# A change to a kernel

A Trainium2 kernel in Tile for eight cores. Each change is traced through the code before it is run; then its result is given, and at the end why.

## The inputs

From the reference program:

~~~python
D_MODEL = 1024
BATCH = 1
SEQ = 512
DEPTH = 2
GRID_W = 64
CTX_LEN = 256
EPS = 1e-6
N_REC = (DEPTH + 1) // 2
N_ATT = DEPTH // 2
A_HEADS = 4
A_KEY = 128
A_VAL = D_MODEL // (2 * A_HEADS)
A_QK = A_HEADS * A_KEY
A_V = A_HEADS * A_VAL
B_HEADS = 4
B_VAL = D_MODEL // (2 * B_HEADS)
B_KEY = B_VAL // 2
B_QK = B_HEADS * B_KEY
B_V = B_HEADS * B_VAL
B_GATE_RANK = 16
GLA_GATE_NORM = 16.0
LA_CHUNK = 32
REC_WIDTHS = (A_QK, A_QK, A_QK, A_V, A_V, B_QK, B_QK, B_V, B_GATE_RANK, B_GATE_RANK, B_V)
REC_IN = sum(REC_WIDTHS)
REC_OUT = A_V + B_V
C_HEAD_DIM = 64
C_HEADS = D_MODEL // C_HEAD_DIM
C_KV_HEADS = 4
C_Q = C_HEADS * C_HEAD_DIM
C_KV = C_KV_HEADS * C_HEAD_DIM
WINDOW = 128
ATT_BLOCK = 128
ROPE_BASE = 10000.0
FFN_HIDDEN = -(-(8 * D_MODEL) // (3 * 256)) * 256
kernel_name = 'hybrid_hgrn2_gla_swa_dit_block'
_drawn_inputs = setup_float32
def setup_float32(seed: int = 0) -> dict:
    key = jax.random.key(0)
    ks = jax.random.split(key, 19)
    def nrm(k, shape, fan_in, gain=1.0):
        return jax.random.normal(k, shape, jnp.float32) * (gain * fan_in ** -0.5)
    return {
        'x': jax.random.normal(ks[0], (BATCH, SEQ, D_MODEL), jnp.float32),
        'c': jax.random.normal(ks[1], (BATCH, D_MODEL), jnp.float32),
        'ctx': jax.random.normal(ks[2], (BATCH, CTX_LEN, D_MODEL), jnp.float32),
        'c_ctx': jax.random.normal(ks[3], (D_MODEL,), jnp.float32),
        'ada_w': nrm(ks[4], (DEPTH, D_MODEL, 6 * D_MODEL), D_MODEL, 0.5),
        'ada_b': 0.02 * jax.random.normal(ks[5], (DEPTH, 6 * D_MODEL), jnp.float32),
        'norm_g': 1.0 + 0.05 * jax.random.normal(ks[6], (DEPTH, 4, D_MODEL), jnp.float32),
        'rec_w_in': nrm(ks[7], (N_REC, D_MODEL, REC_IN), D_MODEL),
        'rec_w_out': nrm(ks[8], (N_REC, REC_OUT, D_MODEL), REC_OUT),
        'rec_lb_logits': 0.5 * jax.random.normal(ks[9], (N_REC + 1, 2, A_QK), jnp.float32),
        'rec_w_g2': nrm(ks[10], (N_REC, 2, B_GATE_RANK, B_QK), B_GATE_RANK),
        'rec_b_g2': 0.1 * jax.random.normal(ks[11], (N_REC, 2, B_QK), jnp.float32),
        'rec_gn_a': 1.0 + 0.05 * jax.random.normal(ks[12], (N_REC, A_VAL), jnp.float32),
        'rec_gn_b': 1.0 + 0.05 * jax.random.normal(ks[13], (N_REC, B_VAL), jnp.float32),
        'att_w_qkv': nrm(ks[14], (N_ATT, D_MODEL, C_Q + 2 * C_KV), D_MODEL),
        'att_w_o': nrm(ks[15], (N_ATT, C_Q, D_MODEL), C_Q),
        'att_sink': 0.5 * jax.random.normal(ks[16], (N_ATT, C_HEADS), jnp.float32),
        'ffn_w_in': nrm(ks[17], (DEPTH, D_MODEL, 2 * FFN_HIDDEN), D_MODEL),
        'ffn_w_out': nrm(ks[18], (DEPTH, FFN_HIDDEN, D_MODEL), FFN_HIDDEN),
    }
def setup_float32(seed=0):
    import zlib
    import numpy as np
    out = dict(_drawn_inputs(seed))
    spreads = {}
    factors = {'rec_lb_logits': 6.447,
     'rec_b_g2': 5.602,
     'rec_gn_a': 5.418,
     'rec_gn_b': 5.057,
     'att_sink': 8.0}
    for name, (base, spread) in spreads.items():
        noise = np.random.default_rng([zlib.crc32(name.encode()), seed]).standard_normal(out[name].shape)
        drawn = base * np.exp(spread * noise) if base else spread * noise
        out[name] = __import__('jax').numpy.asarray(drawn.astype(out[name].dtype))
    for name, factor in factors.items():
        out[name] = (out[name] * factor).astype(out[name].dtype)
    return out
def setup_inputs():
    return {k: jnp.asarray(v).astype(jnp.bfloat16) for k, v in setup_float32(0).items()}
~~~

## The kernel

This version passes the check below. Parts that the changes do not touch are left out, as marked.

~~~python
import numpy as np
import ml_dtypes
import concourse.bass as bass
from concourse import mybir
BF = mybir.dt.bfloat16
F32 = mybir.dt.float32
U16 = mybir.dt.uint16
A = mybir.AluOpType
AF = mybir.ActivationFunctionType
AX = mybir.AxisListType
G8 = [list(range(8))]
DBG = None
EPS = 1e-6
ALL = ("core_a", "core_b", "hbm")
PAIR = ("core_a", "core_b")
def input_shard_spec():
    return {
        "rec_lb_logits": (None, "hbm", PAIR),
        "rec_w_g2": (None, "hbm", None, PAIR),
        "rec_b_g2": (None, "hbm", PAIR),
        "ffn_w_out": (None, ALL, None),
    }
def bf(a):
    return np.ascontiguousarray(a).astype(ml_dtypes.bfloat16)
def make_consts():
# ... lines 26 to 28 left out
    sel = np.zeros((128, 64), np.float32)
# ... lines 30 to 38 left out
    c["cmask"] = np.ascontiguousarray(np.tile(m, (1, 6)))
# ... lines 40 to 56 left out
    add = np.where(ok, 0.0, -1e30).astype(np.float32)
# ... lines 58 to 76 left out
def kernel(tc, ins, outs):
    nc = tc.nc
    out = outs[0]
    pid = nc.partition_id()
# ... lines 81 to 83 left out
    ds = bass.ds
    def dbg(name, ap, dt=F32):
        if DBG is None or not isinstance(DBG, dict):
            return
        t = nc.dram_tensor("dbg_" + name, list(ap.shape), dt)
        nc.gpsimd.dma_start(out=t[:], in_=ap)
        DBG[name] = "dbg_" + name
    with tc.sbuf_pool(name="w", bufs=1) as wp, \
# ... lines 92 to 94 left out
        mix = tc.sbuf_pool(name="mix", bufs=1)
        mp = mix.__enter__()
        sp = mp
        def lnexp():
            nc.scalar.preload_act_table_set("natural_log_exp_and_others")
        def b2():
            return p2.tile([128, 2, 512], F32, name="b2")
        def b1():
            return p1.tile([128, 512], F32, name="b1")
        def keep(rhs, n):
            ps = b1()
            for _ in range(n):
                nc.tensor.matmul(ps[:, 0:rhs.shape[-1]], lhsT=ident, rhs=rhs, start=True, stop=True)
        def hold(dst, src):
            nc.gpsimd.tensor_copy(dst, src)
        def nodep(i, group):
            tc.declare_no_dep(i.ins, group=group, reason="the slots written are distinct")
        def b2h():
            return p2.tile([128, 2, 1024], BF, name="b2h", tag="b2")
        def b1h():
            return p1.tile([128, 1024], BF, name="b1h", tag="b1")
        ld = nc.sync.dma_start
        lnexp()
        smc = sp.tile([16, 128], BF, name="smc")
        ld(out=smc[0:8, :], in_=ins["c"][0, :].rearrange("(a b) -> a b", a=8))
        ld(out=smc[8:16, :], in_=ins["c_ctx"][:].rearrange("(a b) -> a b", a=8))
        cs = wp.tile([128, 320], BF, name="cs")
        ld(out=cs[:], in_=cst["cst"][:, :])
        ident = cs[:, 0:128]
        sel = cs[:, 128:192]
        rot = cs[:, 192:320]
        gld = nc.gpsimd.dma_start
        W = ins["rec_w_in"]
        wlr = mp.tile([128, 8, 16], BF, name="wlr")
        ld(out=wlr[:], in_=W[0, :, ds(d * 16 + 3584, 16)].rearrange("(k p) c -> p k c", p=128))
        wg2 = mp.tile([16, 128], BF, name="wg2")
        gld(out=wg2[:, 0:64], in_=ins["rec_w_g2"][0, 0, :, :])
        gld(out=wg2[:, 64:128], in_=ins["rec_w_g2"][0, 0, :, :])
        ada = ins["ada_w"]
        adab = ins["ada_b"]
        aw0 = mp.tile([128, 8, 256], BF, name="aw0", tag="aw")
        ld(out=aw0[:], in_=ada[0, :, ds(pid * 256, 256)].rearrange("(k p) c -> p k c", p=128))
        ab0 = sp.tile([1, 256], BF, name="ab0")
        gld(out=ab0[:], in_=adab[0:1, ds(pid * 256, 256)])
        pb = wp.tile([128, 4], F32, name="pb")
        gld(out=pb[:], in_=cst["pb"][:, :])
        eps = pb[:, 3:4]
        sm = sp.tile([96, 128], BF, name="sm")
        nc.vector.memset(sm[:], 0.0)
        nc.scalar.dma_start(out=sm[0:64, :], in_=ins["norm_g"].rearrange("l n (a b) -> (l n a) b", b=128))
        perm = mp.tile([128, 128], BF, name="perm")
        ld(out=perm[:], in_=cst["perm"][ds(d, 1), :, :].rearrange("a p f -> (a p) f"))
# ... lines 147 to 151 left out
        xu = wp.tile([128, 2, 6144], BF, name="xu", tag="wqkv")
        x_sb = xu[:, 0, :].rearrange("p (t c) -> p t c", t=6)
        uT = xu[:, 1, :].rearrange("p (k t) -> p k t", k=8)
# ... lines 155 to 158 left out
        def wcol(name, off, n):
            t = mp.tile([128, 8, n], BF, name=name)
            ld(out=t[:], in_=W[0, :, ds(off, n)].rearrange("(k p) c -> p k c", p=128))
            return t
        def wsl(off, n):
            return W[0, :, ds(off, n)].rearrange("(k p) c -> p k c", p=128)
        xo = sp.tile([96, 1024], BF, name="xo")
        ld(out=xo[0:64, :], in_=ins["x"][0, ds(pid * 64, 64), :])
        ld(out=xo[64:96, :], in_=ins["ctx"][0, ds(pid * 32, 32), :])
        wz = wcol("wz", d * 512 + hh * 128 + 512, 128)
        wqk = mp.tile([128, 8, 128], BF, name="wqk")
        ld(out=wqk[:, :, 0:64], in_=wsl(hh * 64 + 2560, 64))
        ld(out=wqk[:, :, 64:128], in_=wsl(hh * 64 + 2816, 64))
        wq = wcol("wq", hh * 128, 128)
        wv = mp.tile([128, 8, 256], BF, name="wv")
        ld(out=wv[:, :, 0:128], in_=wsl(hh * 128 + 1536, 128))
        ld(out=wv[:, :, 128:256], in_=wsl(hh * 128 + 3072, 128))
        cmask = mp.tile([128, 768], U16, name="cmask")
        ld(out=cmask[:], in_=cst["cmask"][:, :])
        rst = mp.tile([128, 768], BF, name="rst")
        ld(out=rst[:], in_=cst["rst"][:, :])
        ab1 = sp.tile([1, 512], BF, name="ab1")
        ld(out=ab1[:], in_=adab[0:1, ds(pid * 512 + 2048, 512)])
        ab2 = wp.tile([1, 768], BF, name="ab2")
        ld(out=ab2[:], in_=adab[1:2, ds(pid * 768, 768)])
        aw1 = mp.tile([128, 8, 512], BF, name="aw1", tag="aw")
        ld(out=aw1[:], in_=ada[0, :, ds(pid * 512 + 2048, 512)].rearrange("(k p) c -> p k c", p=128))
        wg = wp.tile([128, 8, 1024], BF, name="wg", tag="wg")
        ld(out=wg[:, :, 0:512], in_=W[0, :, 2048:2560].rearrange("(k p) c -> p k c", p=128))
        ld(out=wg[:, :, 512:1024], in_=W[0, :, 3616:4128].rearrange("(k p) c -> p k c", p=128))
        rope = wp.tile([128, 2, 64], F32, name="rope")
        ld(out=rope[:], in_=cst["rope"][ds(pid, 1), :, :, :].rearrange("a p c t -> (a p) c t"))
        amask = wp.tile([128, 642], BF, name="amask")
        ld(out=amask[:], in_=cst["amask"][ds(pid, 1), :, :].rearrange("a p c -> (a p) c"))
        snk = wp.tile([128, 8], BF, name="snk")
        sk = ins["att_sink"][0, :].rearrange("(r e) -> e r", e=2)
        for e in range(2):
            ld(out=snk[e * 64:(e + 1) * 64, :], in_=sk[e:e + 1, :].to_broadcast([64, 8]))
        wout = wp.tile([128, 8, 1024], BF, name="wout", tag="wout")
        ld(out=wout[:], in_=ins["rec_w_out"][0].rearrange("(k p) c -> p k c", p=128))
        def ffn_load(l):
            wi = wp.tile([128, 8, 704], BF, name="wi%d" % l, tag="wi")
            fi = ins["ffn_w_in"]
            ld(out=wi[:, :, 0:352], in_=fi[l, :, ds(pid * 352, 352)].rearrange("(k p) c -> p k c", p=128))
            ld(out=wi[:, :, 352:704], in_=fi[l, :, ds(pid * 352 + 2816, 352)].rearrange("(k p) c -> p k c", p=128))
            return wi
        def ffn_load_out(l, mark=None):
            wo = wp.tile([128, 3, 1024], BF, name="wo%d" % l, tag="wo")
            if mark is not None:
                hold(wo[:, 0:3:2, 0:1], mark.unsqueeze(1).to_broadcast([128, 2, 1]))
            ld(out=wo[:, 0:2, :], in_=ins["ffn_w_out"][l, 0:256, :].rearrange("(k p) c -> p k c", p=128))
            ld(out=wo[0:96, 2, :], in_=ins["ffn_w_out"][l, 256:352, :])
            return wo
        ones = wp.tile([128, 128], BF, name="ones")
# ... lines 213 to 216 left out
        wlrT = mp.tile([16, 1024], BF, name="wlrT", tag="v")
# ... lines 218 to 221 left out
        wgl = mp.tile([128, 8, 128], BF, name="wgl", tag="EB")
# ... lines 223 to 225 left out
        e0 = sp.tile([128, 16], F32, name="e0")
        nc.scalar.activation(e0[:], smp[:, 0:16], AF.Exp, scale=-1.0)
        nc.vector.tensor_scalar(e0[:], e0[:], 1.0, None, A.add)
        nc.vector.reciprocal(e0[:], e0[:])
        s16 = wp.tile([128, 2, 8], BF, name="s16")
        nc.vector.tensor_tensor(s16[:].rearrange("p a b -> p (a b)"), smp[:, 0:16], e0[:], A.mult)
        def mods(parts):
            ps = b2()[:, 0, :]
            o = 0
            mo = wp.tile([128, 2 * sum(p[2] for p in parts)], F32, name="mo" + parts[0][3])
            views, sent = [], []
            for (aw, ab, n, name) in parts:
                for i in range(o, o + n):
                    c = i - o
                    for k in range(8):
                        nc.tensor.matmul(ps[:, 2 * i:2 * i + 2], lhsT=aw[:, k, c * 128:(c + 1) * 128], rhs=s16[:, :, k],
                                         start=(k == 0), stop=False)
                    nc.tensor.matmul(ps[:, 2 * i:2 * i + 2], lhsT=ab[0:1, c * 128:(c + 1) * 128], rhs=ones[0:1, 0:2],
                                     start=False, stop=True)
                al = wp.tile([128, 8, 2 * n], F32, name="ma" + name)
                sent.append((al, o, n))
                views.append(al[:].rearrange("p r (i v) -> p (r i) v", v=2))
                o += n
            nc.vector.tensor_copy(mo[:], ps[:, 0:2 * o])
            alls = [al[:] for (al, _, _) in sent]
            with tc.collective(replica_groups=G8, shared_outs=alls, sems=1) as cc:
                (sem,) = cc.sems
                inc = 0
                for (al, o, n) in sent:
                    inc = inc + cc.remote_dma_broadcast_einops(al[:], mo[:, 2 * o:2 * (o + n)], remote_sem=sem, repeat="R p f -> S p R f")
                cc.wait_inc(sem, inc, acquire=alls)
            return views
        def ng(l, n):
            return smt[:, (l * 4 + n) * 8:(l * 4 + n) * 8 + 8]
        def bc(ap, n):
            return ap.unsqueeze(2).to_broadcast([ap.shape[0], ap.shape[1], n])
        def gscale(sc, g, name, add1):
            t = wp.tile([128, 8, 2], F32, name=name)
            nc.vector.scalar_tensor_tensor(t[:], sc, 1.0 if add1 else 0.0, bc(g, 2), A.add, A.mult)
            return t
        def expand(src, name, n, pool=None, tag=None):
            t = (pool or wp).tile([128, 8, n], BF, name=name, tag="ex" + (tag or name))
            nc.gpsimd.tensor_copy(t[:, :, 0:64], src[:, :, 0:1].to_broadcast([128, 8, 64]))
            if n > 64:
                nc.gpsimd.tensor_copy(t[:, :, 64:96], src[:, :, 1:2].to_broadcast([128, 8, 32]))
            return t
        smp2 = b1h()
        nc.tensor.transpose(smp2[:, 0:96], sm[:], ident[0:96, 0:96])
        smt = wp.tile([128, 96], F32, name="smt")
        nc.scalar.copy(smt[:], smp2[:, 0:96])
        (m0a,) = mods([(aw0, ab0, 2, "0a")])
        nbg = wp.tile([128, 1], F32, name="nbg")
        nc.vector.tensor_scalar(nbg[:], smt[:, 84:85], -1.0, None, A.mult)
        B0 = m0a[:, 0:8, :]
        A0 = gscale(m0a[:, 8:16, :], ng(0, 0), "A0", True)
        keep(aw0[:, 0, :], 14)
        ss = sp.tile([128, 8], F32, name="ss")
        rs = sp.tile([128, 8], F32, name="rs")
        tl = [b2h(), b2h(), b2h(), b1h(), b1h()]
        up = [tl[k // 2][:, k % 2, :] if k < 6 else tl[k - 3] for k in range(8)]
        for g in range(3):
            t = 2 * g
            jk = sp.tile([128, 1024], BF, name="jk", tag="STA")
            nc.scalar.activation(jk[:], x_sb[:, t, :], AF.Square, accum_out=ss[:, t:t + 1])
            jk2 = sp.tile([128, 1024], BF, name="jk2", tag="STB")
            nc.vector.scalar_tensor_tensor(jk2[:], x_sb[:, t + 1, :], 1.0, x_sb[:, t + 1, :], A.mult, A.mult, accum_out=ss[:, t + 1:t + 2])
            nc.scalar.activation(rs[:, t:t + 2], ss[:, t:t + 2], AF.Ln, scale=1.0 / 1024, bias=eps)
            nc.scalar.activation(rs[:, t:t + 2], rs[:, t:t + 2], AF.Exp, scale=-0.5)
            for e in range(2):
                nc.vector.tensor_scalar(x_sb[:, t + e, :], x_sb[:, t + e, :], rs[:, t + e:t + e + 1], None, A.mult)
            for e in range(2):
                for k in range(8):
                    nc.tensor.transpose(up[k][:, (t + e) * 128:(t + e + 1) * 128], x_sb[:, t + e, k * 128:(k + 1) * 128], perm[:])
        for k in (0, 1, 2, 3, 4, 5, 6, 7):
            ps = up[k]
            if k in (0, 2, 5):
                nc.scalar.activation(uT[:, k, 0:256], ps[:, 0:256], AF.Identity, bias=B0[:, k, 1:2], scale=A0[:, k, 1:2])
                nc.scalar.activation(uT[:, k, 256:768], ps[:, 256:768], AF.Identity, bias=B0[:, k, 0:1], scale=A0[:, k, 0:1])
            else:
                nc.vector.tensor_scalar(uT[:, k, 0:256], ps[:, 0:256], A0[:, k, 1:2], B0[:, k, 1:2], A.mult, A.add)
                nc.vector.tensor_scalar(uT[:, k, 256:768], ps[:, 256:768], A0[:, k, 0:1], B0[:, k, 0:1], A.mult, A.add)
        lbt = sp.tile([128, 4], F32, name="lbt")
# ... lines 308 to 313 left out
        lb, oml, lbm1 = lbt[:, 0:1], lbt[:, 1:2], lbt[:, 2:3]
        dbg("uT", uT, BF)
        def t2(name, dt=F32, n=384, tag=None):
            return sp.tile([128, 2, n], dt, name=name, tag=tag or name)
        def fl(t):
            return t[:].rearrange("p a b -> p (a b)")
# ... lines 320 to 325 left out
        def pmm(ps, w, g, m=128, ks=range(8)):
            for k in ks:
                nc.tensor.matmul(ps[0:m, g, 0:384], lhsT=w[:, k, :], rhs=uT[:, k, g * 384:(g + 1) * 384],
                                 start=(k == 0), stop=(k == 7))
        def vproj(g):
            ps = b1()
            for e in range(2):
                t = 2 * g + e
                for k in range(8):
                    nc.tensor.matmul(ps[:, e * 256:(e + 1) * 256], lhsT=uT[:, k, t * 128:(t + 1) * 128], rhs=wv[:, k, :],
                                     start=(k == 0), stop=(k == 7))
            return ps
        def vevac(g, ps):
            h = slice(2 * g, 2 * g + 2)
            nc.scalar.copy(v[:, h, :].rearrange("p a b -> p (a b)"), ps[:])
            nc.gpsimd.tensor_copy(vm[0:64, h, 0, :], v[0:64, h])
            nc.gpsimd.tensor_copy(vm[64:128, h, 1, :], v[64:128, h])
        def scan(src, name):
            b = sp.tile([128, 12, 64], F32, name="b" + name, tag="ta")
            nc.vector.tensor_tensor_scan(b[:].rearrange("p a b -> p (a b)"), rst[:], fl(src), 0.0, A.mult, A.add)
            c = sp.tile([128, 12, 64], F32, name="c" + name)
            nc.vector.tensor_tensor(c[:], b[:], b[:, :, 31:32].to_broadcast([128, 12, 64]), A.subtract)
            dd = sp.tile([128, 12], F32, name="d" + name)
            nc.vector.tensor_tensor(dd[:, 0:11], c[:, 0:11, 63], b[:, 1:12, 31], A.add)
            return c, dd
        so = sp.tile([96, 4], F32, name="so")
        jo = sp.tile([96, 1024], BF, name="jo", tag="STA")
        nc.scalar.preload_act_table(AF.Sigmoid)
        nc.scalar.activation(jo[:], xo[:], AF.Square, accum_out=so[:, 0:1])
        zp = b2()
        xp = b2()
        ko = (1, 0, 3, 2, 4, 6, 5, 7)
        def part(ps, w, k):
            for g in range(2):
                nc.tensor.matmul(ps[:, g, 0:384], lhsT=w[:, k, :], rhs=uT[:, k, g * 384:(g + 1) * 384],
                                 start=(k == ko[0]), stop=(k == ko[-1]))
        for (ps, w, k) in ((zp, wz, 1), (zp, wz, 0), (zp, wz, 3), (zp, wz, 2), (xp, wgl, 1), (zp, wz, 4), (xp, wgl, 0), (zp, wz, 6),
# ... lines 363 to 365 left out
        xp = xp[:, :, 0:384]
        sg = t2("sg")
        nc.scalar.activation(sg[:], zp, AF.Sigmoid)
        lnexp()
        lf = t2("lf", tag="tg")
        nc.scalar.activation(lf[:], sg[:], AF.Ln, scale=oml, bias=lb)
        bg2 = smt[:, 84:85]
        xa = t2("xa", tag="tf")
        rn = t2("rn", tag="tb")
        nc.scalar.activation(xa[:], xp, AF.Abs, bias=bg2)
        nc.scalar.activation(rn[:], xp, AF.Relu, scale=-1.0, bias=nbg[:])
        nc.scalar.activation(xa[:], xa[:], AF.Exp, scale=-1.0)
        nc.scalar.activation(xa[:], xa[:], AF.Ln, bias=1.0)
        vm = mp.tile([128, 6, 2, 256], BF, name="vm")
        nc.gpsimd.memset(vm[:], 0.0)
        Rall = sp.tile([128, 2, 12, 128], BF, name="Rall")
        for a in range(2):
            nc.gpsimd.memset(Rall[:, a, 0, :], 0.0)
        ST = {}
        for nm in "AB":
            ST[nm] = t2("ST" + nm, BF)
            nc.gpsimd.memset(ST[nm][:], 0.0)
        ka = t2("ka", BF)
        nc.vector.tensor_scalar(ka[:], sg[:], lbm1, oml, A.mult, A.add)
        cA, dA = scan(lf, "A")
        E1 = t2("E1", BF)
        E2 = t2("E2", BF)
        EB = t2("EB", BF)
        DA = sp.tile([128, 12], F32, name="DA")
        DB = sp.tile([128, 12], F32, name="DB")
        nc.scalar.activation(fl(E2), cA[:].rearrange("p a b -> p (a b)"), AF.Exp, scale=-1.0)
        nc.scalar.activation(DA[:, 0:11], dA[:, 0:11], AF.Exp)
        nc.scalar.activation(fl(E1), cA[:].rearrange("p a b -> p (a b)"), AF.Exp, bias=pb[:, 2:3])
        gB = t2("gB", tag="te")
        nc.vector.tensor_tensor(gB[:], xa[:], rn[:], A.add)
        ki = t2("ki", BF)
        nc.vector.tensor_tensor(ki[:], ka[:], E2[:], A.mult)
        cB, dB = scan(gB, "B")
        nc.scalar.activation(so[:, 1:2], so[:, 0:1], AF.Ln, scale=1.0 / 1024, bias=eps[0:96])
        nc.scalar.activation(so[:, 2:3], so[:, 1:2], AF.Exp, scale=-0.5)
        xon = sp.tile([96, 1024], BF, name="xon", tag="sq")
        nc.vector.tensor_scalar(xon[:], xo[:], so[:, 2:3], None, A.mult)
        qkp = b2()
        pmm(qkp, wqk, 0)
        pmm(qkp, wqk, 1)
        qkp = qkp[:, :, 0:384]
        v = mp.tile([128, 6, 256], BF, name="v", tag="v")
        v0 = vproj(0)
        kB = sp.tile([64, 2, 384], BF, name="kB")
        kTA = sp.tile([128, 6, 128], BF, name="kTA", tag="kTA")
        kTB = sp.tile([128, 6, 64], BF, name="kTB")
# ... lines 417 to 425 left out
        qkB = t2("qkB", BF)
# ... lines 427 to 430 left out
        uo = sp.tile([128, 8, 96], BF, name="uo")
        ut = sp.tile([128, 8, 96], BF, name="ut", tag="qs")
# ... lines 433 to 438 left out
        R = {"A": Rall[:, 0], "B": Rall[:, 1]}
        Q = {}
        U = {}
        def updates(base, nm, kd, kT, vo):
            ps = b2() if base == 0 else p1.tile([128, 1, 512], F32, name="b1u", tag="b1")
            for t in range(base, min(base + 4, 6)):
                o = t - base
                nc.tensor.matmul(ps[0:kd, o // 2, (o % 2) * 256:(o % 2 + 1) * 256].rearrange("p (a b) -> p a b", b=128),
                                 lhsT=kT[:, t, :], rhs=vm[:, t, :, vo:vo + 128], start=True, stop=True)
            U[nm, base] = ps
        def chain(n, which="AB"):
            base = 0 if n < 8 else 4
            o = n - base * 2
            for (nm, kd, kT, D, vo) in heads:
                if nm not in which:
                    continue
                u = U[nm, base][0:kd, o // 4, (o % 4) * 128:(o % 4 + 1) * 128]
                q = sp.tile([128, 128], F32, name="Q" + nm, bufs=3)
                if n == 0:
                    nc.vector.tensor_copy(q[0:kd], u)
                else:
                    nc.vector.scalar_tensor_tensor(q[0:kd], Q[nm][0:kd], D[0:kd, n - 1:n], u, A.mult, A.add)
                Q[nm] = q
                if nm == "A" or n % 2 == 0:
                    nc.scalar.activation(R[nm][0:kd, n + 1, :], q[0:kd], AF.Copy, scale=D[0:kd, n:n + 1])
                else:
                    nc.gpsimd.tensor_scalar(R[nm][0:kd, n + 1, :], q[0:kd], D[0:kd, n:n + 1], None, A.mult)
        def score_mm(kd, kk, qq):
            ps = b2()
            for t in range(6):
                g, o = t // 3, (t % 3) * 128
                nc.tensor.matmul(ps[:, g, o:o + 128], lhsT=kk[0:kd, g, o:o + 128], rhs=qq[0:kd, g, o:o + 128], start=True, stop=True)
            return ps
        def score_mask(nm, ps):
            nc.vector.copy_predicated(ST[nm][:], cmask[:].rearrange("p (a b) -> p a b", a=2), ps[:, :, 0:384])
        updates(0, "A", 128, kTA, 0)
        qp = b2()
# ... lines 476 to 481 left out
        nc.scalar.copy(kTB[:], tb[:, 0:768].rearrange("p (a b) -> p a b", b=128)[:, :, 64:128])
        pmm(qp, wq, 1, ks=range(4))
        updates(0, "B", 64, kTB, 128)
        pmm(qp, wq, 1, ks=range(4, 8))
        qp = qp[:, :, 0:384]
        v2 = vproj(2)
        for n in range(4, 8):
            chain(n, "A")
            chain(n - 4, "B")
        nc.scalar.preload_act_table(AF.Sigmoid)
        sq = t2("sq", BF, tag="sq")
        nc.scalar.activation(sq[:], qp, AF.Sigmoid)
        vevac(2, v2)
        qs = t2("qs", BF)
        nc.vector.tensor_tensor(qs[:], qp, sq[:], A.mult)
        qd = t2("qd", BF)
        nc.vector.tensor_tensor(qd[:], qs[:], E1[:], A.mult)
        pk = b2()
        for g in range(2):
            nc.tensor.matmul(pk[0:64, g, 0:384], lhsT=sel, rhs=qkB[:, g, :], start=True, stop=True)
        nc.scalar.copy(kB[:], pk[0:64, :, 0:384])
        for n in range(4, 8):
            chain(n, "B")
        sA = score_mm(128, ki, qd)
        updates(4, "A", 128, kTA, 0)
        updates(4, "B", 64, kTB, 128)
        sB = score_mm(64, kB, qkB)
        chain(8)
        score_mask("A", sA)
# ... lines 511 to 513 left out
        st = sp.tile([128, 8, 192], BF, name="st")
        oo = [b2(), b2()]
        qs_ = {"A": qd, "B": qkB}
        def odst(t, a):
            if t < 2:
                return oo[t][:, 1, a * 128:(a + 1) * 128]
            return oo[(t - 2) // 2][:, 0, a * 256 + (t % 2) * 128:a * 256 + (t % 2 + 1) * 128]
        for t in range(6):
            for a, (nm, kd, kT, D, vo) in enumerate(heads):
# ... lines 523 to 531 left out
        rvs_ = [sp.tile([128, 8, 192], BF, name="rv%d" % i) for i in range(2)]
# ... lines 533 to 544 left out
        X = wp.tile([128, 8, 96], F32, name="X")
        xt = b1h()
        for k in range(8):
            nc.tensor.transpose(xt[:, k * 96:(k + 1) * 96], xo[:, k * 128:(k + 1) * 128], ident[0:96, 0:96])
        gman.__exit__(None, None, None)
        wqkv = wp.tile([128, 8, 1536], BF, name="wqkv", tag="wqkv")
        ld(out=wqkv[:], in_=ins["att_w_qkv"][0].rearrange("(k p) c -> p k c", p=128))
        wi0 = ffn_load(0)
        wo0 = ffn_load_out(0)
        aw2 = wp.tile([128, 8, 768], BF, name="aw2", tag="wg")
        ld(out=aw2[:], in_=ada[1, :, ds(pid * 768, 768)].rearrange("(k p) c -> p k c", p=128))
        yo = sp.tile([128, 8, 96], F32, name="yo", tag="tf")
        ysq = sp.tile([128, 2, 384], BF, name="ysq", tag="EB")
        rr = t2("rr", tag="tg")
        yg = t2("yg", tag="te")
        yT = sp.tile([128, 8, 96], BF, name="yT", tag="qs")
        yof = yo[:].rearrange("p (a f) t -> p a (f t)", a=2)
# ... lines 562 to 569 left out
        for a in range(2):
            nc.vector.scalar_tensor_tensor(gt[:, a, :], gp[:, a, 0:384], smt[:, 82 + a:83 + a], gs[:, a, :], A.mult, A.mult)
            nc.vector.tensor_tensor(yg[:, a, :], yof[:, a, :], gt[:, a, :], A.mult)
            nc.scalar.activation(rr[:, a, :], gn[:, a, 0:384], AF.Ln, scale=1.0 / 128, bias=eps)
            nc.scalar.activation(rr[:, a, :], rr[:, a, :], AF.Exp, scale=-0.5)
        nc.scalar.copy(X[:].rearrange("p a b -> p (a b)"), xt[:, 0:768])
        for a in range(2):
            nc.vector.tensor_tensor(yT[:, 4 * a:4 * a + 4, :].rearrange("p f t -> p (f t)"), yg[:, a, :], rr[:, a, :], A.mult)
        (m0b,) = mods([(aw1, ab1, 4, "0b")])
        M1 = gscale(m0b[:, 0:8, :], ng(0, 1), "M1", False)
        A2 = gscale(m0b[:, 16:24, :], ng(0, 2), "A2", True)
        M2 = gscale(m0b[:, 24:32, :], ng(0, 3), "M2", False)
        M1x, A2x, B2x, M2x = expand(M1, "M1x", 96), expand(A2, "A2x", 96), expand(m0b[:, 8:16, :], "B2x", 96), expand(M2, "M2x", 96)
        y2 = [b2(), b2()]
        for dt in range(8):
            for f in range(8):
                nc.tensor.matmul(y2[dt // 4][:, 0, (dt % 4) * 96:(dt % 4 + 1) * 96], lhsT=wout[:, f, dt * 128:(dt + 1) * 128], rhs=yT[:, f, :],
                                 start=(f == 0), stop=(f == 7))
        def rstd(src, n, name):
            ps = b1()
            for k in range(8):
                nc.tensor.matmul(ps[:, 0:n], lhsT=ones[:], rhs=src[:, k * n:(k + 1) * n], start=(k == 0), stop=(k == 7))
            r0 = sp.tile([128, n], F32, name="rsl" + name)
            r = sp.tile([128, n], BF, name="rst" + name)
            nc.scalar.activation(r0[:], ps[:, 0:n], AF.Ln, scale=1.0 / 1024, bias=eps)
            nc.scalar.activation(r[:], r0[:], AF.Exp, scale=-0.5)
            return r[:].unsqueeze(1).to_broadcast([128, 8, n])
        def resid(ps, n, Mx, Xin, name, dt=F32):
            s = sp.tile([128, 8, n], BF, name="rsq")
            w = sp.tile([128, 8, n], BF, name="rw")
            w2 = sp.tile([128, 8, n], BF, name="rw2")
            Xn = wp.tile([128, 8, n], dt, name="X" + name)
            fh = lambda t, i: t[:, 4 * i:4 * i + 4, :].rearrange("p f t -> p (f t)")
            for i in range(2):
                nc.scalar.activation(fh(s, i), ps[i][:, 0, 0:4 * n], AF.Square)
            for i in range(2):
                nc.vector.tensor_tensor(fh(w, i), ps[i][:, 0, 0:4 * n], fh(Mx, i), A.mult)
            r = rstd(s[:].rearrange("p a b -> p (a b)"), n, name + "a")
            for i in range(2):
                h = slice(4 * i, 4 * i + 4)
                nc.vector.tensor_tensor(w2[:, h], w[:, h], r[:, h], A.mult)
            for i in range(2):
                h = slice(4 * i, 4 * i + 4)
                nc.vector.tensor_tensor(Xn[:, h], Xin[:, h], w2[:, h], A.add)
            return Xn
        def norm(Xn, n, Ax, Bx, name):
            s = sp.tile([128, 8, n], BF, name="nsq")
            w = sp.tile([128, 8, n], BF, name="nw")
            w2 = sp.tile([128, 8, n], BF, name="nw2")
            hs = sp.tile([128, 8, n], BF, name="h" + name)
# ... lines 620 to 628 left out
            for i in range(2):
                h = slice(4 * i, 4 * i + 4)
                nc.vector.tensor_tensor(hs[:, h], w2[:, h], Bx[:, h], A.add)
            return hs
        def ffn(h, n, wi, wo, name, after=None, pre=None):
            ha = [sp.tile([128, 8, 4, n], BF, name="ha%s%d" % (name, i), tag="ha%d" % i) for i in range(2)]
# ... lines 635 to 642 left out
            if pre is not None:
                pre()
            ng_, rg = (2, 4) if n == 96 else (1, 8)
            N = rg * n
            nc.scalar.preload_act_table(AF.Silu)
            keep(h[:, 0:4, :].rearrange("p a b -> p (a b)"), 10 if n == 96 else 8)
            act = sp.tile([128, 3, 8 * n], BF, name="act" + name, tag="act")
            for m in range(3):
# ... lines 651 to 659 left out
                for g in range(ng_):
                    sl = sp.tile([128, N], BF, name="sl" + name, tag="sl", bufs=3)
# ... lines 662 to 668 left out
            for (lo, hi) in pieces:
                Ps.append(sp.tile([128, 8, hi - lo, n], BF, name="P%s%d" % (name, lo), tag="P%d" % lo))
                rvs.append(sp.tile([128, 8, (hi - lo) * n], BF, name="rv%s%d" % (name, lo), tag="rv%d" % lo))
            alls = [rv[:] for rv in rvs]
            with tc.collective(replica_groups=G8, shared_outs=alls, sems=3) as cc:
                incs = []
                for c, (lo, hi) in enumerate(pieces):
                    P = Ps[c]
# ... lines 677 to 705 left out
        sp = fp
        dbg("X1", X1[:])
        rq = fp.tile([128, 4, 2, 128], BF, name="rq")
        nc.gpsimd.memset(rq[:], 0.0)
        am0 = fp.tile([128, 8, 321], BF, name="am0")
        nc.gpsimd.tensor_copy(am0[:, :, 0:320], amask[:, 0:320].unsqueeze(1).to_broadcast([128, 8, 320]))
        nc.gpsimd.tensor_copy(am0[:, :, 320:321], snk[:].unsqueeze(2))
        h0 = norm(X1, 96, A2x, B2x, "0")
        wao = wp.tile([128, 8, 1024], BF, name="wao", tag="wout")
        def load_wao(mark):
            hold(wao[:, 0:8:4, 0:1], mark.unsqueeze(1).to_broadcast([128, 2, 1]))
            ao = ins["att_w_o"][0].rearrange("(p two j e) c -> p two e j c", p=2, two=2, j=4)
            for p in range(2):
                for e in range(2):
                    ld(out=wao[e * 64:(e + 1) * 64, p * 4:(p + 1) * 4, :], in_=ao[p, e])
        late_mods = {}
        def second_mods():
            (m1,) = mods([(aw2, ab2, 6, "1")])
            A3 = gscale(m1[:, 8:16, :], ng(1, 0), "A3", True)
            M3 = gscale(m1[:, 16:24, :], ng(1, 1), "M3", False)
            A4 = gscale(m1[:, 32:40, :], ng(1, 2), "A4", True)
            M4 = gscale(m1[:, 40:48, :], ng(1, 3), "M4", False)
            A3x, B3x = expand(A3, "A3x", 96), expand(m1[:, 0:8, :], "B3x", 96)
            M3x, A4x, B4x = expand(M3, "M3x", 64, wp, "M1x"), expand(A4, "A4x", 64, wp, "A2x"), expand(m1[:, 24:32, :], "B4x", 64, wp, "B2x")
            late_mods.update(A3x=A3x, B3x=B3x, M3x=M3x, A4x=A4x, B4x=B4x, M4=M4)
        f0 = ffn(h0, 96, wi0, wo0, "f0", load_wao, second_mods)
        A3x, B3x, M3x, A4x, B4x, M4 = [late_mods[k] for k in ("A3x", "B3x", "M3x", "A4x", "B4x", "M4")]
        wqp = wp.tile([128, 8, 1024], BF, name="wqp", tag="wg")
# ... lines 734 to 747 left out
        qp = b2()
        def qproj(f):
            for k in range(8):
                nc.tensor.matmul(qp[:, 0, f * 64:(f + 1) * 64], lhsT=wqp[:, k, f * 128:(f + 1) * 128], rhs=h1[:, k, 0:64], start=(k == 0), stop=(k == 7))
        qproj(0)
        qproj(1)
        qb = sp.tile([128, 8, 64], BF, name="qb")
        kvl = sp.tile([128, 4, 64], BF, name="kvl")
        kvc = sp.tile([128, 4, 32], BF, name="kvc")
        kb = sp.tile([128, 2, 64], BF, name="kb")
# ... lines 758 to 760 left out
        k1 = sp.tile([128, 2, 64], F32, name="k1")
        k2 = sp.tile([128, 2, 64], F32, name="k2")
# ... lines 763 to 776 left out
        KL = fp.tile([128, 4, 8, 64], BF, name="KL")
        KC = fp.tile([128, 4, 8, 32], BF, name="KC")
# ... lines 779 to 783 left out
        q1 = sp.tile([128, 8, 64], F32, name="q1")
        q2 = sp.tile([128, 8, 64], F32, name="q2")
# ... lines 786 to 792 left out
        def kwin(f, lo, n):
            return KL[:, f].rearrange("p r t -> p (r t)")[:, ds(half * 128 + lo, n)]
        Vr = fp.tile([128, 2, 5, 128], BF, name="Vr")
        Vl = fp.tile([128, 2, 5, 128], BF, name="Vl")
# ... lines 797 to 799 left out
        nm = sp.tile([128, 8], F32, name="nm")
        dn = sp.tile([128, 8], F32, name="dn")
        rd = sp.tile([128, 8], F32, name="rd")
        oT = sp.tile([128, 2, 256], BF, name="oT")
        Kl = fp.tile([128, 2, 640], BF, name="Kl")
        nc.scalar.copy(Kl[:, :, 0:384], KL[:, 0:2].rearrange("p f r t -> p f (r t)")[:, :, ds(half * 128, 384)])
        nc.vector.tensor_copy(Kl[:, :, 384:640], KC[:, 0:2].rearrange("p f r t -> p f (r t)"))
        def hd(r):
            g, jj = r // 2, r % 2
            return g // 2, slice((g % 2) * 64, (g % 2) * 64 + 64), jj
        Pqs = {}
        def att_scores(r):
            p = hd(r)[0]
            lt = rq[:, 2 * p + r % 2, (r // 2) % 2, :]
            ps = b2()
            for b in range(2):
                nc.tensor.matmul(ps[:, b, 0:321], lhsT=ident, rhs=am0[:, r, :] if b == 0 else amask[:, 321:642], start=True, stop=False)
                nc.tensor.matmul(ps[:, b, 0:320], lhsT=lt, rhs=Kl[:, p, b * 320:(b + 1) * 320], start=False, stop=True)
            sc = slice(r, r + 1)
            nc.vector.reduce_max(nm[:, sc], ps[:, :, 0:321], axis=AX.XY, negate=True)
            Pq = sp.tile([128, 2, 321], BF, name="Pq", bufs=4)
            nc.scalar.activation(Pq[:], ps[:, :, 0:321], AF.Exp, bias=nm[:, sc], accum_out=dn[:, sc])
            Pqs[r] = Pq
        Pns, PTs, pts, pvs = {}, {}, {}, {}
        def att_norm(r):
            sc = slice(r, r + 1)
            nc.vector.reciprocal(rd[:, sc], dn[:, sc])
            Pns[r] = sp.tile([128, 2, 320], BF, name="Pn", bufs=3)
            nc.vector.tensor_scalar(Pns[r][:], Pqs[r][:, :, 0:320], rd[:, sc], None, A.mult)
        def att_transpose(r):
            pts[r] = b1h()
            for kt in range(5):
                nc.tensor.transpose(pts[r][:, kt * 128:(kt + 1) * 128], Pns[r][:].rearrange("p a b -> p (a b)")[:, kt * 128:(kt + 1) * 128], ident)
        def att_evac(r):
            PTs[r] = sp.tile([128, 640], BF, name="PT", bufs=3)
            (nc.scalar.copy if r % 2 == 0 else nc.vector.tensor_copy)(PTs[r][:], pts[r][:, 0:640])
        def att_values(r):
            p = hd(r)[0]
            pvs[r] = b1()
            for kt in range(5):
                nc.tensor.matmul(pvs[r][:, 0:128], lhsT=Vr[:, p, kt, :], rhs=PTs[r][:, kt * 128:(kt + 1) * 128], start=(kt == 0), stop=(kt == 4))
        def att_out(r):
            p, pr, jj = hd(r)
            nc.scalar.copy(oT[pr, p, jj * 128:(jj + 1) * 128], pvs[r][pr, 0:128])
# ... lines 844 to 874 left out
        fa = [wp.tile([64, 8, 512], BF, name="fa%d" % i, tag=("wqkv", "wg")[i]) for i in range(2)]
        with tc.collective(replica_groups=G8, shared_outs=[fa[0][:], fa[1][:]], sems=2) as cc:
            incs = []
            for i in range(2):
# ... lines 879 to 881 left out
                fo = sp.tile([64, 512], BF, name="fo%d" % i)
# ... lines 883 to 893 left out
~~~

## The check

Each version is built for the chip and then run in the instruction-level simulator with its race detector on. The run must end, and the outputs must be finite and agree with the reference within bounds. A version can fail by a data race, a semaphore race, a deadlock, NaN or inf, wrong values, a read of memory that it has not written, or a refusal by the build. The simulator fills memory that was never written with NaN and refuses most reads of bytes that still belong to an earlier tile. Tile gives a tile its slot at its first write; tiles of one tag take their slots in the order in which the code first writes them, while other ready work may be reordered; a deadlock over slots is found when the kernel is built.

## Change 1, to the kernel above

~~~diff
--- before.py
+++ after.py
@@ -183,6 +183,8 @@
         ld(out=ab2[:], in_=adab[1:2, ds(pid * 768, 768)])
         aw1 = mp.tile([128, 8, 512], BF, name="aw1", tag="aw")
         ld(out=aw1[:], in_=ada[0, :, ds(pid * 512 + 2048, 512)].rearrange("(k p) c -> p k c", p=128))
+        aw2 = wp.tile([128, 8, 768], BF, name="aw2", tag="wi")
+        ld(out=aw2[:], in_=ada[1, :, ds(pid * 768, 768)].rearrange("(k p) c -> p k c", p=128))
         wg = wp.tile([128, 8, 1024], BF, name="wg", tag="wg")
         ld(out=wg[:, :, 0:512], in_=W[0, :, 2048:2560].rearrange("(k p) c -> p k c", p=128))
         ld(out=wg[:, :, 512:1024], in_=W[0, :, 3616:4128].rearrange("(k p) c -> p k c", p=128))
@@ -229,19 +231,22 @@
         nc.vector.reciprocal(e0[:], e0[:])
         s16 = wp.tile([128, 2, 8], BF, name="s16")
         nc.vector.tensor_tensor(s16[:].rearrange("p a b -> p (a b)"), smp[:, 0:16], e0[:], A.mult)
-        def mods(parts):
-            ps = b2()[:, 0, :]
-            o = 0
-            mo = wp.tile([128, 2 * sum(p[2] for p in parts)], F32, name="mo" + parts[0][3])
-            views, sent = [], []
+        def mods_mm(ps, parts):
+            i = 0
             for (aw, ab, n, name) in parts:
-                for i in range(o, o + n):
-                    c = i - o
+                for c in range(n):
                     for k in range(8):
                         nc.tensor.matmul(ps[:, 2 * i:2 * i + 2], lhsT=aw[:, k, c * 128:(c + 1) * 128], rhs=s16[:, :, k],
                                          start=(k == 0), stop=False)
                     nc.tensor.matmul(ps[:, 2 * i:2 * i + 2], lhsT=ab[0:1, c * 128:(c + 1) * 128], rhs=ones[0:1, 0:2],
                                      start=False, stop=True)
+                    i += 1
+            return ps
+        def mods_send(ps, parts):
+            o = 0
+            mo = wp.tile([128, 2 * sum(p[2] for p in parts)], F32, name="mo" + parts[0][3])
+            views, sent = [], []
+            for (aw, ab, n, name) in parts:
                 al = wp.tile([128, 8, 2 * n], F32, name="ma" + name)
                 sent.append((al, o, n))
                 views.append(al[:].rearrange("p r (i v) -> p (r i) v", v=2))
@@ -273,9 +278,7 @@
         nc.tensor.transpose(smp2[:, 0:96], sm[:], ident[0:96, 0:96])
         smt = wp.tile([128, 96], F32, name="smt")
         nc.scalar.copy(smt[:], smp2[:, 0:96])
-        (m0a,) = mods([(aw0, ab0, 2, "0a")])
-        nbg = wp.tile([128, 1], F32, name="nbg")
-        nc.vector.tensor_scalar(nbg[:], smt[:, 84:85], -1.0, None, A.mult)
+        (m0a,) = mods_send(mods_mm(b1(), [(aw0, ab0, 2, "0a")]), [(aw0, ab0, 2, "0a")])
         B0 = m0a[:, 0:8, :]
         A0 = gscale(m0a[:, 8:16, :], ng(0, 0), "A0", True)
         keep(aw0[:, 0, :], 14)
@@ -296,6 +299,8 @@
             for e in range(2):
                 for k in range(8):
                     nc.tensor.transpose(up[k][:, (t + e) * 128:(t + e + 1) * 128], x_sb[:, t + e, k * 128:(k + 1) * 128], perm[:])
+            for _ in range((12, 6, 28)[g]):
+                nc.tensor.transpose(tl[4][:, 768:896], x_sb[:, t + 1, 0:128], perm[:])
         for k in (0, 1, 2, 3, 4, 5, 6, 7):
             ps = up[k]
             if k in (0, 2, 5):
@@ -351,7 +356,6 @@
         so = sp.tile([96, 4], F32, name="so")
         jo = sp.tile([96, 1024], BF, name="jo", tag="STA")
         nc.scalar.preload_act_table(AF.Sigmoid)
-        nc.scalar.activation(jo[:], xo[:], AF.Square, accum_out=so[:, 0:1])
         zp = b2()
         xp = b2()
         ko = (1, 0, 3, 2, 4, 6, 5, 7)
@@ -372,8 +376,10 @@
         bg2 = smt[:, 84:85]
         xa = t2("xa", tag="tf")
         rn = t2("rn", tag="tb")
+        ka = t2("ka", BF)
+        nc.vector.tensor_scalar(ka[:], sg[:], lbm1, oml, A.mult, A.add)
         nc.scalar.activation(xa[:], xp, AF.Abs, bias=bg2)
-        nc.scalar.activation(rn[:], xp, AF.Relu, scale=-1.0, bias=nbg[:])
+        nc.vector.tensor_scalar(rn[:], xp, bg2, 0.0, A.add, A.min)
         nc.scalar.activation(xa[:], xa[:], AF.Exp, scale=-1.0)
         nc.scalar.activation(xa[:], xa[:], AF.Ln, bias=1.0)
         vm = mp.tile([128, 6, 2, 256], BF, name="vm")
@@ -385,8 +391,6 @@
         for nm in "AB":
             ST[nm] = t2("ST" + nm, BF)
             nc.gpsimd.memset(ST[nm][:], 0.0)
-        ka = t2("ka", BF)
-        nc.vector.tensor_scalar(ka[:], sg[:], lbm1, oml, A.mult, A.add)
         cA, dA = scan(lf, "A")
         E1 = t2("E1", BF)
         E2 = t2("E2", BF)
@@ -397,10 +401,11 @@
         nc.scalar.activation(DA[:, 0:11], dA[:, 0:11], AF.Exp)
         nc.scalar.activation(fl(E1), cA[:].rearrange("p a b -> p (a b)"), AF.Exp, bias=pb[:, 2:3])
         gB = t2("gB", tag="te")
-        nc.vector.tensor_tensor(gB[:], xa[:], rn[:], A.add)
+        nc.vector.tensor_tensor(gB[:], xa[:], rn[:], A.subtract)
         ki = t2("ki", BF)
         nc.vector.tensor_tensor(ki[:], ka[:], E2[:], A.mult)
         cB, dB = scan(gB, "B")
+        nc.scalar.activation(jo[:], xo[:], AF.Square, accum_out=so[:, 0:1])
         nc.scalar.activation(so[:, 1:2], so[:, 0:1], AF.Ln, scale=1.0 / 1024, bias=eps[0:96])
         nc.scalar.activation(so[:, 2:3], so[:, 1:2], AF.Exp, scale=-0.5)
         xon = sp.tile([96, 1024], BF, name="xon", tag="sq")
@@ -485,21 +490,24 @@
         pmm(qp, wq, 1, ks=range(4, 8))
         qp = qp[:, :, 0:384]
         v2 = vproj(2)
+        nc.scalar.preload_act_table(AF.Sigmoid)
+        pk = b2()
+        for g in range(2):
+            nc.tensor.matmul(pk[0:64, g, 0:384], lhsT=sel, rhs=qkB[:, g, :], start=True, stop=True)
+        mps = mods_mm(b1(), [(aw1, ab1, 4, "0b"), (aw2, ab2, 6, "1")])
+        sq = t2("sq", BF, tag="sq")
+        qs = t2("qs", BF)
+        qd = t2("qd", BF)
         for n in range(4, 8):
             chain(n, "A")
             chain(n - 4, "B")
-        nc.scalar.preload_act_table(AF.Sigmoid)
-        sq = t2("sq", BF, tag="sq")
-        nc.scalar.activation(sq[:], qp, AF.Sigmoid)
-        vevac(2, v2)
-        qs = t2("qs", BF)
-        nc.vector.tensor_tensor(qs[:], qp, sq[:], A.mult)
-        qd = t2("qd", BF)
+            if n == 5:
+                nc.scalar.activation(sq[:], qp, AF.Sigmoid)
+                vevac(2, v2)
+                nc.vector.tensor_tensor(qs[:], qp, sq[:], A.mult)
         nc.vector.tensor_tensor(qd[:], qs[:], E1[:], A.mult)
-        pk = b2()
-        for g in range(2):
-            nc.tensor.matmul(pk[0:64, g, 0:384], lhsT=sel, rhs=qkB[:, g, :], start=True, stop=True)
         nc.scalar.copy(kB[:], pk[0:64, :, 0:384])
+        m0b, m1 = mods_send(mps, [(aw1, ab1, 4, "0b"), (aw2, ab2, 6, "1")])
         for n in range(4, 8):
             chain(n, "B")
         sA = score_mm(128, ki, qd)
@@ -513,6 +521,8 @@
         chain(10)
         st = sp.tile([128, 8, 192], BF, name="st")
         oo = [b2(), b2()]
+        for _ in range(7):
+            nc.tensor.matmul(oo[0][:, 0, 0:384], lhsT=ident, rhs=uT[:, 0, 0:384], start=True, stop=True)
         qs_ = {"A": qd, "B": qkB}
         def odst(t, a):
             if t < 2:
@@ -546,13 +556,13 @@
         xt = b1h()
         for k in range(8):
             nc.tensor.transpose(xt[:, k * 96:(k + 1) * 96], xo[:, k * 128:(k + 1) * 128], ident[0:96, 0:96])
+        nc.scalar.copy(X[:].rearrange("p a b -> p (a b)"), xt[:, 0:768])
+        keep(wg[:, 0, 0:512], 4)
         gman.__exit__(None, None, None)
         wqkv = wp.tile([128, 8, 1536], BF, name="wqkv", tag="wqkv")
         ld(out=wqkv[:], in_=ins["att_w_qkv"][0].rearrange("(k p) c -> p k c", p=128))
         wi0 = ffn_load(0)
         wo0 = ffn_load_out(0)
-        aw2 = wp.tile([128, 8, 768], BF, name="aw2", tag="wg")
-        ld(out=aw2[:], in_=ada[1, :, ds(pid * 768, 768)].rearrange("(k p) c -> p k c", p=128))
         yo = sp.tile([128, 8, 96], F32, name="yo", tag="tf")
         ysq = sp.tile([128, 2, 384], BF, name="ysq", tag="EB")
         rr = t2("rr", tag="tg")
@@ -572,10 +582,9 @@
             nc.vector.tensor_tensor(yg[:, a, :], yof[:, a, :], gt[:, a, :], A.mult)
             nc.scalar.activation(rr[:, a, :], gn[:, a, 0:384], AF.Ln, scale=1.0 / 128, bias=eps)
             nc.scalar.activation(rr[:, a, :], rr[:, a, :], AF.Exp, scale=-0.5)
-        nc.scalar.copy(X[:].rearrange("p a b -> p (a b)"), xt[:, 0:768])
+        keep(wout[:, 0, 0:512], 6)
         for a in range(2):
             nc.vector.tensor_tensor(yT[:, 4 * a:4 * a + 4, :].rearrange("p f t -> p (f t)"), yg[:, a, :], rr[:, a, :], A.mult)
-        (m0b,) = mods([(aw1, ab1, 4, "0b")])
         M1 = gscale(m0b[:, 0:8, :], ng(0, 1), "M1", False)
         A2 = gscale(m0b[:, 16:24, :], ng(0, 2), "A2", True)
         M2 = gscale(m0b[:, 24:32, :], ng(0, 3), "M2", False)
@@ -605,6 +614,8 @@
             for i in range(2):
                 nc.vector.tensor_tensor(fh(w, i), ps[i][:, 0, 0:4 * n], fh(Mx, i), A.mult)
             r = rstd(s[:].rearrange("p a b -> p (a b)"), n, name + "a")
+            if dt == F32:
+                keep(w[:, 4:8, :].rearrange("p a b -> p (a b)"), 7)
             for i in range(2):
                 h = slice(4 * i, 4 * i + 4)
                 nc.vector.tensor_tensor(w2[:, h], w[:, h], r[:, h], A.mult)
@@ -630,7 +641,7 @@
                 h = slice(4 * i, 4 * i + 4)
                 nc.vector.tensor_tensor(hs[:, h], w2[:, h], Bx[:, h], A.add)
             return hs
-        def ffn(h, n, wi, wo, name, after=None, pre=None):
+        def ffn(h, n, wi, wo, name, after=None):
             ha = [sp.tile([128, 8, 4, n], BF, name="ha%s%d" % (name, i), tag="ha%d" % i) for i in range(2)]
             with tc.collective(replica_groups=G8, shared_outs=[ha[0][:], ha[1][:]], sems=2) as cc:
                 incs = []
@@ -640,8 +651,6 @@
                                                                remote_sem=cc.sems[i], repeat="R p f -> S p R f"))
                 for i in range(2):
                     cc.wait_inc(cc.sems[i], incs[i], acquire=[ha[i][:]])
-            if pre is not None:
-                pre()
             ng_, rg = (2, 4) if n == 96 else (1, 8)
             N = rg * n
             nc.scalar.preload_act_table(AF.Silu)
@@ -718,18 +727,13 @@
             for p in range(2):
                 for e in range(2):
                     ld(out=wao[e * 64:(e + 1) * 64, p * 4:(p + 1) * 4, :], in_=ao[p, e])
-        late_mods = {}
-        def second_mods():
-            (m1,) = mods([(aw2, ab2, 6, "1")])
-            A3 = gscale(m1[:, 8:16, :], ng(1, 0), "A3", True)
-            M3 = gscale(m1[:, 16:24, :], ng(1, 1), "M3", False)
-            A4 = gscale(m1[:, 32:40, :], ng(1, 2), "A4", True)
-            M4 = gscale(m1[:, 40:48, :], ng(1, 3), "M4", False)
-            A3x, B3x = expand(A3, "A3x", 96), expand(m1[:, 0:8, :], "B3x", 96)
-            M3x, A4x, B4x = expand(M3, "M3x", 64, wp, "M1x"), expand(A4, "A4x", 64, wp, "A2x"), expand(m1[:, 24:32, :], "B4x", 64, wp, "B2x")
-            late_mods.update(A3x=A3x, B3x=B3x, M3x=M3x, A4x=A4x, B4x=B4x, M4=M4)
-        f0 = ffn(h0, 96, wi0, wo0, "f0", load_wao, second_mods)
-        A3x, B3x, M3x, A4x, B4x, M4 = [late_mods[k] for k in ("A3x", "B3x", "M3x", "A4x", "B4x", "M4")]
+        A3 = gscale(m1[:, 8:16, :], ng(1, 0), "A3", True)
+        M3 = gscale(m1[:, 16:24, :], ng(1, 1), "M3", False)
+        A4 = gscale(m1[:, 32:40, :], ng(1, 2), "A4", True)
+        M4 = gscale(m1[:, 40:48, :], ng(1, 3), "M4", False)
+        A3x, B3x = expand(A3, "A3x", 96), expand(m1[:, 0:8, :], "B3x", 96)
+        M3x, A4x, B4x = expand(M3, "M3x", 64, wp, "M1x"), expand(A4, "A4x", 64, wp, "A2x"), expand(m1[:, 24:32, :], "B4x", 64, wp, "B2x")
+        f0 = ffn(h0, 96, wi0, wo0, "f0", load_wao)
         wqp = wp.tile([128, 8, 1024], BF, name="wqp", tag="wg")
         for p in range(2):
             for e in range(2):
~~~

### Trace

**Step 1. Hunks in order.**
1. `aw2` load moves up beside `aw1`; its tag changes from "wg" to "wi" in `wp`.
2. `mods` splits into `mods_mm` (PSUM matmuls) and `mods_send` (copy, collective); several parts may share one PSUM tile.
3. The "0a" call uses `b1()` instead of `b2()`; `nbg` is removed.
4. Filler transposes go to `tl[4][:, 768:896]`.
5. The `jo` Square is removed from before `zp`.
6. `ka` moves up; `rn` becomes a vector `min`.
7. `gB` subtracts; the `jo` Square reappears after `scan(gB, "B")`.
8. `pk` and the "0b"+"1" matmuls move before the chains; sigmoid, `vevac` and `qs` move inside the loop; one send covers both parts.
9. Seven filler matmuls write `oo[0][:, 0, 0:384]`.
10. The `X` copy moves up; `keep` is added on `wg` and `wout`.
11. `resid` gains a `keep`.
12. `ffn` loses `pre`; the scales for layer 1 become straight code.

**Step 2. `aw2` under "wi".** It holds 8*768*2 = 12288 bytes against 11264 for `wi0`, so the slot grows 1 KiB; the total cannot be formed from the printed lines. The first write of "wi" is now `aw2`, then `wi0`. Readers of `aw2` are the matmuls of `mods_mm`, which precede `wi0 = ffn_load(0)` and need nothing from it. The order is consistent.

**Step 3. `mods_mm` indices and bits.** For "0b" c runs 0..3 with i 0..3; for "1" c runs 0..5 with i 4..9, so columns 0..19 of one bank are written. Each group runs k = 0..7 plus the bias before the next begins. The Trainium skill's PSUM page says a `first_mm` clears bits, not data, across the bank; finished groups therefore keep their sums. `mods_send` copies `ps[:, 0:20]` into `mo0b` and sends 0:8 and 8:20. One semaphore takes both broadcasts, but the only wait is on the sum `inc`, which a single broadcast cannot meet.

**Step 4. Filler transposes.** `tl[4]` is 1024 bf16 wide, `up[7]` uses columns 0:768, and the filler uses 768:896. Nothing reads the filler, and 2-byte transposes overwrite on one engine. The regions are disjoint.

**Step 5. The sign of `rn`.** Before: relu(-(xp+b)). Now: min(xp+b, 0), its negative. `gB = xa - rn` equals the old `xa + rn`. At x = -2 both give xa + 2. The vector instruction has one PSUM tensor and a `[128,1]` fp32 scalar from `smt`, which is legal. No other printed line uses `nbg`. `ka` reads `sg`, already written, and changes nothing in value.

**Step 6. The moved `jo` Square.** Does moving the first write alter the order within its tag? The tile is
`jo = sp.tile([96, 1024], BF, name="jo", tag="STA")`,
with `sp = mp`, the "mix" pool opened with `bufs=1`. One slot serves "STA". The other users are `jk` (g = 0, 1, 2) and
`ST[nm] = t2("ST" + nm, BF)`. Since `t2` passes `tag=tag or name`, ST["A"] has tag "STA" too.

Before the change the first writes ran: jk, jk, jk, jo (Square), ST["A"] (memset). The only access to `jo` was that Square, so its slot came free at once.

After the change `nc.gpsimd.memset(ST[nm][:], 0.0)` stands before `nc.scalar.activation(jo[:], xo[:], AF.Square, accum_out=so[:, 0:1])`. The `jo = sp.tile(...)` line remains above, but a slot goes to a tile at its first write. The order is now jk, jk, jk, ST["A"], jo. The Square must wait until ST["A"] is released.

**Step 7. When is ST["A"] released?** Its later writer in the printed code is `score_mask("A", sA)`, a `copy_predicated` into `ST[nm][:]`; the release cannot come before it. Does that depend on `jo`? The chain forward from the Square:
- Square writes `so[:, 0:1]`; Ln reads it into `so[:, 1:2]`; Exp gives `so[:, 2:3]`.
- `nc.vector.tensor_scalar(xon[:], xo[:], so[:, 2:3], None, A.mult)` makes `xon`, tag "sq".
- `sq = t2("sq", BF, tag="sq")` takes the same single slot, first written by the Sigmoid at n == 5. Written after `xon` in code, it needs `xon` written and released.
- `qs` multiplies by `sq`, `qd` multiplies `qs`, and `sA = score_mm(128, ki, qd)` reads `qd`.
- `score_mask("A", sA)` reads `sA`.

So the Square waits for ST["A"]'s release, the release waits for `score_mask("A")`, and that waits, through `sq` and `xon`, for the Square. The cycle is closed by printed lines. There is no second slot to break it, and reordering of other ready work does not help, because every edge is data or slot order. No access runs into stale bytes here, since the allocator never grants `jo` the slot.

**Step 8. The early `pk`.** At that point the three "b2" tiles, counted by `tl` filling eight banks as 3×2 + 2, are U["A",0], `qp` and U["B",0]. `pk` waits for one to be freed; `qp` is freed by the `qs` product and U["A",0] by chain(7, "A"), neither needing PE work after `pk`. Taken alone this stalls but does not lock. The `mps` tile in "b1" sits beside `v2`; `vevac(2)` and the `mo` copy free both before `updates(4, ...)` asks. What `tb` and the left-out lines hold is not printed.

**Step 9. Remaining places.** The `oo[0]` filler precedes the output matmuls on the same engine, and `uT` is still live because `wqkv` is first written later; the start flags of the output matmuls are left out. `keep(wg...)` follows the `X` copy that frees `xt`. `gman` is opened in left-out lines, so its effect on the moved copy is not judged. `wg` has only `wqp` after it. `ffn` is partly left out; the `keep` in `resid` reads `w` after its write. The layer 1 expansions into "exM1x" etc. still follow the printed layer 0 uses of `M1x` and `A2x`; `B2x` is used by `norm(X1, ...)` before them.

**Step 10. Weighing.** Arithmetic, semaphore sums and PSUM columns hold. The slot cycle of steps 6 and 7 arises on every schedule and appears before any run, when the slots are laid out. A space refusal from 1 KiB of growth is only possible. The forecast is a deadlock over the "STA" slot.

Verdict before the run: it deadlocks (chance of passing: 4 in 100).

### Result

The version deadlocked.

~~~text
concourse.bass_interp.DeadlockException: Deadlock detected!
Tile jo_421 (needed by I-503, InstActivation from kernel.py::408) is waiting for a slot of tag 'STA' of pool 'mix' (bufs=1); all of that tag's slots are held by STA_475.
Tile b1_556 (needed by I-557, InstMatmult from kernel.py::340) is waiting for a slot of tag 'b1' (without tag= or offset=, a tile's tag is its name) of pool 'p1' (bufs=2); all of that tag's slots are held by b1_526, b1h_546.
Tile wqkv_993 (needed by I-994, InstDMACopy from kernel.py::563) is waiting for a slot of tag 'wqkv' (without tag= or offset=, a tile's tag is its name) of pool 'w' (bufs=1); all of that tag's slots are held by xu_142.
Tile wi0_995 (needed by I-996, InstDMACopy from kernel.py::204) is waiting for a slot of tag 'wi' of pool 'w' (bufs=1); all of that tag's slots are held by aw2_172.
If the tiles on a line above must be live at the same time, raise bufs= for their tag or give some of them another tag.
Core 0, ins I-504, InstActivation from kernel.py::409 deadlocked waiting for instruction I-503, InstActivation from kernel.py::408 to complete in instruction I-504
Core 0, ins I-505, InstActivation from kernel.py::410 deadlocked waiting for instruction I-504, InstActivation from kernel.py::409 to complete in instruction I-505
Core 0, ins I-507, InstTensorScalarPtr from kernel.py::412 deadlocked waiting for instruction I-505, InstActivation from kernel.py::410 to complete in instruction I-507
Core 0, ins I-553, InstTensorCopy from kernel.py::345 deadlocked waiting for instruction I-505, InstActivation from kernel.py::410 to start in instruction I-553
Core 0, ins I-554, InstTensorCopy from kernel.py::346 deadlocked waiting for instruction I-553, InstTensorCopy from kernel.py::345 to complete in instruction I-554
Core 0, ins I-555, InstTensorCopy from kernel.py::347 deadlocked waiting for instruction I-553, InstTensorCopy from kernel.py::345 to complete in instruction I-555
[cut]
~~~

## Trying a fix

Steps 6 and 7 found this cycle: I-503 is the late Square writing jo_421, and STA_475 is ST["A"], memset first. The other three slot waits are likely downstream. Moving both ST memsets below the Square restores the "STA" order without undoing its move or taking space.

~~~diff
--- before.py
+++ after.py
@@ -389,7 +389,4 @@
             nc.gpsimd.memset(Rall[:, a, 0, :], 0.0)
         ST = {}
-        for nm in "AB":
-            ST[nm] = t2("ST" + nm, BF)
-            nc.gpsimd.memset(ST[nm][:], 0.0)
         cA, dA = scan(lf, "A")
         E1 = t2("E1", BF)
@@ -407,4 +404,7 @@
         cB, dB = scan(gB, "B")
         nc.scalar.activation(jo[:], xo[:], AF.Square, accum_out=so[:, 0:1])
+        for nm in "AB":
+            ST[nm] = t2("ST" + nm, BF)
+            nc.gpsimd.memset(ST[nm][:], 0.0)
         nc.scalar.activation(so[:, 1:2], so[:, 0:1], AF.Ln, scale=1.0 / 1024, bias=eps[0:96])
         nc.scalar.activation(so[:, 2:3], so[:, 1:2], AF.Exp, scale=-0.5)
~~~

The Square now needs only the last jk released, and the ST["A"] memset waits only for the Square. Both memsets still precede score_mask, and no tile or byte is added. A left-out reader of ST before the Square is unlikely. The risks are a hidden second fault: the early pk and mps slots, the oo filler beside left-out start flags, the work moved inside gman, and the 1 KiB growth of "wi". They look smaller than the cure is sure. Chance of passing: 84 in 100.

The patched version passed the check.

The pass confirms the cycle, and that the other slot waits followed from it. The patch cures the fault and keeps the late Square. It gives up the early memset of `ST["A"]`; `ST["B"]`, whose tag is "STB", need not have moved. "needs only the last jk released" leaves out the load of `xo`, and "waits only for the Square" leaves out earlier Pool work. The left-out reader was a guess. The patched version was not run on a chip.

## Why change 1 failed

The deciding rule is Tile's, as the check states it: a slot goes to a tile at its first write, and tiles of one tag are first written in code order. Before the change the Square stood ahead of the memset of `ST["A"]`, so `jo`, which nothing else touches, had the slot first and freed it at once. That order alone protected the single slot.

On a chip. The build stops while the instructions are being ordered, so no program exists and nothing reaches a chip.

The trace in hindsight. The forecast was right, by the right cause: steps 6 and 7 decided it. Step 9 is false in "`wg` has only `wqp` after it": `fa[1]` also takes tag "wg". Step 9 is also false in "the printed layer 0 uses of `M1x`": no use of `M1x` is printed beyond its creation; its reader is likely in left-out lines. Step 7 followed only the data and slot route; the message adds the order of activations, with I-553 waiting for I-505 to start. Step 8's count of live "b2" tiles rested partly on left-out lines. The patched version keeps the early `pk`, the shared `mps` bank and `aw2` under "wi", so those doubts settle for the check.

To carry over. When a change moves the first write of a tile that shares a one-slot tag, in either direction, list that tag's first writes in the new code order and check that no tile's last access depends on the first write of a tile after it on the list.
